# A change to a kernel

A Trainium2 kernel in raw Bass. Each change is traced through the code before it is run; then its result is given, and at the end why.

## The inputs

From the reference program:

~~~python
D_MODEL = 1024
BATCH = 1
SEQ = 512
DEPTH = 2
N_EVEN = (DEPTH + 1) // 2
N_ODD = DEPTH // 2
A_HEADS = 8
HEAD_DIM = 64
A_WIDTH = A_HEADS * HEAD_DIM
ATTN_BLOCK = 128
B_WIDTH = D_MODEL // 2
B_BLOCKS = 8
B_BLOCK_DIM = B_WIDTH // B_BLOCKS
CONV_WIDTH = 4
RG_C = 8.0
IN_AB = 3 * A_WIDTH + A_HEADS + 2 * B_WIDTH
C_WIDTH = 2 * D_MODEL
C_GROUPS = 8
C_GROUP_DIM = C_WIDTH // C_GROUPS
C_CHUNK = 128
MEM_LEN = 256
X_HEADS = 4
X_HEAD_DIM = D_MODEL // X_HEADS
N_GROUPS = 4
EXPERTS_PER_GROUP = 8
N_EXPERTS = N_GROUPS * EXPERTS_PER_GROUP
TOP_K = 2
D_EXPERT = D_MODEL // 2
EPS = 1e-6
kernel_name = "hybrid_fox_rglru_gmlp_hmoe"
~~~

The reference program's inputs, by name, type and shape:

~~~text
x: float32 [1, 512, 1024]
mem: float32 [1, 256, 1024]
norm_mix: float32 [2, 1024]
norm_cross: float32 [2, 1024]
norm_mem: float32 [2, 1024]
norm_ffn: float32 [2, 1024]
ab_w_in: float32 [1, 1024, 2568]
ab_f_bias: float32 [1, 8]
ab_q_gain: float32 [1, 64]
ab_k_gain: float32 [1, 64]
ab_conv_w: float32 [1, 4, 512]
ab_conv_b: float32 [1, 512]
ab_wa: float32 [1, 8, 64, 64]
ab_ba: float32 [1, 512]
ab_wx: float32 [1, 8, 64, 64]
ab_bx: float32 [1, 512]
ab_lambda: float32 [1, 512]
ab_w_out: float32 [1, 1024, 1024]
c_w_in: float32 [1, 1024, 4096]
c_b_in: float32 [1, 4096]
c_v_gain: float32 [1, 2048]
c_w_s: float32 [1, 8, 128, 128]
c_b_s: float32 [1, 8, 128]
c_w_out: float32 [1, 2048, 1024]
x_wq: float32 [2, 1024, 1024]
x_wkv: float32 [2, 1024, 2048]
x_wo: float32 [2, 1024, 1024]
x_q_gain: float32 [2, 256]
x_k_gain: float32 [2, 256]
moe_wg: float32 [2, 1024, 4]
moe_bg: float32 [2, 4]
moe_we: float32 [2, 1024, 32]
moe_be: float32 [2, 32]
moe_w_gate: float32 [2, 32, 1024, 512]
moe_w_up: float32 [2, 32, 1024, 512]
moe_w_down: float32 [2, 32, 512, 1024]
~~~

## The kernel

This version passes the check below. Parts that the changes do not touch are left out, as marked.

~~~python
from contextlib import ExitStack
import concourse.bass as bass
from concourse import mybir
F32 = mybir.dt.float32
F32R = mybir.dt.float32r
U32 = mybir.dt.uint32
I32 = mybir.dt.int32
ACT = mybir.ActivationFunctionType
ALU = mybir.AluOpType
AX = mybir.AxisListType
P = 128
D = 1024
KD = D // P
T = 512
TM = T // P
# ... lines 16 to 23 left out
X_HEADS, X_DIM = 4, 256
A_W = A_HEADS * A_DIM
B_W = 512
CONV = 4
RG_C = 8.0
C_W = 2048
C_GROUPS, C_DIM = 8, 256
GROUPS, PER_GROUP = 4, 8
EXPERTS = GROUPS * PER_GROUP
FE = 512
KF = FE // P
SLOTS = 64
CAP = 56
PASSES = -(-T // CAP)
BIG = 1e30
PAIRS = EXPERTS // 2
BATCHES = PAIRS // 2
STAGES = 6
OVER = 26
GATE, UP, TURN, Y, GATHER, MIX, SEL = 0, 1, 2, 3, 5, 6, 5
FIRST_BANKS = (GATHER, Y, MIX + 1, TURN)
LAST_MIX = ((6, 7, 5, 1), (2, 4, 3, 0))
# ... lines 46 to 53 stand in the diff
THIN = (KD - 1) * 2 * ROUTES + ROUTES + P
STEPS = 4
def dense_plan():
    plan, unit = {}, 0
    for layer in range(LAYERS):
        dense = ([("in", 10), ("out", 4)] if layer % 2 == 0 else [("cin", 16), ("cout", 8)])
        for name, units in dense + [("kv", 6), ("xq", 4), ("kv3", 2), ("xo", 4)]:
            plan[name, layer] = (unit, units)
            unit += units
        plan["moe", layer] = (unit, EXPERTS * 6)
        unit += EXPERTS * 6
    return plan
PLAN = dense_plan()
def filled(b):
    return SLOTS if b < 2 else CAP
# ... lines 69 to 83 stand in the diff
    return where, nth, prev
SLOT, NTH_LOAD, USED_BY = ring_plan()
STEP0 = {}
_steps = 0
for _key, (_u, _n) in PLAN.items():
    if _key[0] != "moe":
        STEP0[_key] = _steps
        _steps += STEPS * _n
def steps_of(name):
    return 16 if name == "cout" else 8
def first_step(name, layer, c):
    return STEP0["kv3", layer] if (name, c) == ("kv", 3) else STEP0[name, layer] + steps_of(name) * c
def round_plan():
    names, half = [], {}
    for l in range(LAYERS):
        names += [("nmix", l, m) for m in range(TM)]
        if l % 2 == 0:
            fox = [(("f", l, 0), 0), (("in", l, 0), 1), (("in", l, 1), 0), (("in", l, 2), 1), (("cT", l, 0), 0),
                   (("qT", l, 0), 0), (("kT", l, 0), 0), (("in", l, 3), 1)]
            fox += [(("top", l, r), 0) for r in range(4)] + [(("in", l, 4), 0)]
# ... lines 104 to 123 left out
        names += [("route", l, 0), ("logits", l, 0), ("rank", l, 0), ("total", l, 0)]
        half["route", l, 0] = 0
    nth, used = {}, [0, 0]
    last = 1
    for name in names:
        half.setdefault(name, 1 - last)
        last = half[name]
        nth[name] = used[last]
        used[last] += 1
    return {name: i for i, name in enumerate(names)}, half, nth
# ... lines 134 to 137 left out
PLAIN = {}
for _name in ROUND:
    if _name[0] not in DENSE and _name[0] != "mix":
        PLAIN[_name] = len(PLAIN)
# ... lines 142 to 146 left out
for _name, _parts, _shape in (("fbias", A_HEADS, (1,)), ("qg", A_DIM, (1,)), ("kg", A_DIM, (1,)),
# ... lines 148 to 150 left out
                              ("rbias", P, (LAYERS, GROUPS + EXPERTS))):
# ... lines 152 to 156 left out
def program(nc, A, out):
    ctx = ExitStack()
    with ctx:
# ... lines 160 to 166 left out
        def sb(name, shape, dt=F32, over=None, skip=0):
            if over is None:
                off = at[0]
                at[0] += -(-width(shape) // 32) * 32
            else:
                off = spot[over][0] + skip
                assert skip + width(shape) <= spot[over][1], (name, over)
            spot[name] = (off, width(shape))
            return nc.alloc_sbuf_tensor_at(name, shape, dt, offset=off)
        def sem(name):
            return ctx.enter_context(nc.semaphore(name))
        x = sb("x", [P, TM, D])
        ring = sb("ring", [P, RING, UNIT])
# ... lines 180 to 182 left out
        slot6 = sb("slot6", [P, UNIT], over="split_buf")
        acts = sb("acts", [P, 8192])
        ah = sb("ah", [P, KD, T], F32R, over="acts")
        al = sb("al", [P, KD, T], F32R, over="acts", skip=16384)
        nat = sb("nat", [P, 2, D])
        slot7 = sb("slot7", [P, UNIT], over="nat")
        gain = sb("gain", [P, 2, D])
        slot8 = sb("slot8", [P, UNIT], over="gain")
        ident = sb("ident", [P, P])
        before = sb("before", [P, P], F32R)
# ... lines 193 to 197 left out
        ids = sb("ids", [P, EXPERTS])
        fold = sb("fold", [2 * ROUTES, ROUTES])
        halfp = sb("halfp", [P, 32])
        onecol = sb("onecol", [P, 1])
        ss = sb("ss", [P, 32])
        rstd = sb("rstd", [P, 32])
        norms = sb("norms", [P, 4, 3, TM])
        mean, vnorm, rnorm, epsn = (norms[:, j, :, :] for j in range(4))
        gcols = sb("gcols", [P, 3 * LAYERS * KD])
        rx = sb("rx", [P, TM])
        xms = sb("xms", [P, 2, TM])
        xrs = sb("xrs", [P, TM])
        grow = sb("grow", [P, LAYERS, KD])
        nmax = sb("nmax", [P, 32])
        rsum = sb("rsum", [P, 32])
        rinv = sb("rinv", [P, 32])
        work = sb("work", [P, 2048])
        slot9 = sb("slot9", [P, UNIT], over="work")
        extra = sb("extra", [P, 16384])
        small = sb("small", [P, PACKED])
        assert at[0] <= nc.sbuf_usable_end, (at[0], nc.sbuf_usable_end)
# ... lines 219 to 224 stand in the diff
            if len(shape) == 2:
                v = v.rearrange("p (a b) -> p a b", b=shape[1])
            return v
        fbias = sm("fbias")
        convw, convb, bab, bxb, lam = sm("convw"), sm("convb"), sm("bab"), sm("bxb"), sm("lam")
        xqg, xkg, gcol, ub, vg, rbias = sm("xqg"), sm("xkg"), sm("gcol"), sm("ub"), sm("vg"), sm("rbias")
        qkg = sb("qkg", [P, 2])
# ... lines 232 to 238 stand in the diff
        rrow = sb("rrow", [P, T], over="thin_w")
        assert at[0] <= nc.sbuf_usable_end, (at[0], nc.sbuf_usable_end)
        E = 1024
        qT = sb("qT", [P, A_PAIRS, T], over="extra", skip=0)
        kT = sb("kT", [P, A_PAIRS, T], over="extra", skip=8 * E)
        qTr = sb("qTr", [P, A_PAIRS, T], F32R, over="extra", skip=16 * E)
        kTr = sb("kTr", [P, A_PAIRS, T], F32R, over="extra", skip=24 * E)
        v0 = sb("v0", [P, TM, A_W], over="extra", skip=32 * E)
        xbT = sb("xbT", [P, 4, T], over="extra", skip=40 * E)
        gbT = sb("gbT", [P, 4, T], over="extra", skip=48 * E)
        kn = sb("kn", [P, TM, A_W], over="extra", skip=56 * E)
        pt0 = sb("pt0", [P, PT_COLS], over="acts", skip=8 * E)
        pt1 = sb("pt1", [P, PT_COLS], over="acts", skip=24 * E)
        pt2 = sb("pt2", [P, PT_COLS], over="nat")
        pt3 = sb("pt3", [P, PT_COLS], over="extra", skip=56 * E)
        negcr = sb("negcr", [P, T], F32R, over="nat", skip=5 * E)
        negm = sb("negm", [P, T], F32R, over="extra", skip=61 * E)
        ov = sb("ov", [P, 2, T], over="work", skip=4096)
        osum = sb("osum", [P, T], over="work")
# ... lines 258 to 263 left out
        negc = sb("negc", [A_HEADS, T], over="work")
        zf = sb("zf", [A_HEADS, T], over="work", skip=2048)
        ef = sb("ef", [A_HEADS, T], over="work", skip=4096)
        assert at[0] <= nc.sbuf_usable_end, (at[0], nc.sbuf_usable_end)
        v1 = sb("v1", [P, TM, C_W], over="extra", skip=0)
        uT = sb("uT", [P, 16, T], over="extra", skip=32 * E)
        gh = sb("gh", [P, 16, T], F32R, over="acts")
        gl = sb("gl", [P, 16, T], F32R, over="extra", skip=32 * E)
        vbias = sb("vbias", [P, 2048], over="nat")
        wsT = sb("wsT", [P, C_GROUPS, P], over="wblk")
        wsn = sb("wsn", [P, C_GROUPS, P], over="acts", skip=28 * E)
        bs = sb("bs", [P, C_GROUPS, P], over="work", skip=4096)
        gt = sb("gt", [P, 2, T], over="work")
        vjunk = sb("vjunk", [P, T], over="extra", skip=36 * E)
        mem = sb("mem", [P, MM, D], over="nat")
        mem_junk = sb("mem_junk", [P, D], over="wblk")
        mh = sb("mh", [P, KD, MEM], F32R, over="extra", skip=0)
        ml = sb("ml", [P, KD, MEM], F32R, over="extra", skip=8 * E)
        xkn = sb("xkn", [P, MM, D], over="extra", skip=24 * E)
        xkT = sb("xkT", [P, KD, MEM], over="extra", skip=32 * E)
        xv = sb("xv", [P, MM, D], over="extra", skip=40 * E)
# ... lines 285 to 310 stand in the diff
        te = sb("te", [P, 2, TM, 2], over="extra", skip=11 * E + 128)
        tew = sb("tew", [P, 2, TM, 4], F32R, over="extra", skip=11 * E + 192)
        xg = sb("xg", [P, 2, KD, 4 * SLOTS], over="extra", skip=12 * E)
        yh = sb("yh", [P, D], F32R, over="acts", skip=0)
        yl = sb("yl", [P, D], F32R, over="acts", skip=4 * E)
        selT = sb("selT", [P, 2, T], F32R, over="acts", skip=8 * E)
        oh = sb("oh", [P, 2, TM, 4 * SLOTS], F32R, over="acts", skip=12 * E)
        sg = sb("sg", [P, FE], over="acts", skip=20 * E)
        hh = sb("hh", [P, FE], over="acts", skip=22 * E)
        hT = sb("hT", [P, KF, 2 * SLOTS], over="acts", skip=24 * E)
        tabw = sb("tabw", [P, EXPERTS, TM, 4], F32R, over="extra", skip=28 * E)
# ... lines 322 to 332 stand in the diff
        stage_used = sem("stage_used")
        consts_ready = sem("consts_ready")
        params = sem("params_loaded")
        x_loaded = [sem(f"x_loaded{m}") for m in range(TM)]
        squares = sem("squares")
        norm_rstd = sem("norm_rstd")
        var_ready, rstd_ready = sem("var_ready"), sem("rstd_ready")
        hi_ready = sem("hi_ready")
        sq_ready, sq_used = sem("sq_ready"), sem("sq_used")
        heads_ready = sem("heads_ready")
        res_added = sem("res_added")
        out_stored = sem("out_stored")
        S = {n: sem(n) for n in (
            "small_loaded0 small_loaded1 small_loaded2 small_hi small_lo "
            "f_z f_e f_ln negc_ready v_ready xb_ready sp_e sp_ln xc_ready rg_sig rg_l rg_exp rg_var "
            "rg_sqrt rec_ready rec_hi rec_lo gate_ready "
            "rows_clear c_rows fs_done fe_done fo_done fo_copied fo_ready fo_hi fo_lo q_turned q_out s_done mx_done p_done pn_done pt_done pt_copied o_done o_hi o_copied "
            "gains_loaded gains_loaded2 gains_turned gains_ready f_scaled k_rounded k_copied gb_scaled u_scaled u_out blocks_loaded mem_loaded spatial_done v_pre v_out vbias_loaded bs_loaded v_scaled ws_loaded ws_masked ws_turned wsT_ready gt_ready gt_hi gt_lo "
            "g_sub g_exp e_sub e_exp cnt_ready tab_ready "
            "small_scaled x_half xt_turned xt_hi xt_lo half_squares x_rstd xn_hi xn_lo xn_low tabw_ready lg_copied oh_tile oh_ready x_gathered xg_ready sel_done selT_ready slot_w wcol_ready silu_done "
            "h_ready hT_done hT_ready yh_ready y_split mixed y_added half_down half_mixed half_out"
        ).split()}
        over_full = [sem(f"over_full{l}") for l in range(LAYERS)]
        over_step = [sem(f"over_step{l}") for l in range(LAYERS)]
        chain, achain, pchain = sem("dve_chain"), sem("act_chain"), sem("pool_chain")
        settled = sem("settled")
# ... lines 359 to 371 left out
                      "out": (A["ab_w_out"][0], 512 * c),
                      "cin": (A["c_w_in"][0], 512 * ((c + 4) % 8)),
                      "kv": (A["x_wkv"][l], 512 * c),
                      "kv3": (A["x_wkv"][l], 512 * 3),
                      "xq": (A["x_wq"][l], 512 * c),
                      "xo": (A["x_wo"][l], 512 * c)}[name]
            k0 = 4 * ((u + 1) % 2) if name == "out" else 4 * (u % 2)
            return kcols(w, col, 512)[:, k0:k0 + 4], 512
        def row_bcast(v, n):
            return v.rearrange("(a n) -> a n", a=1).to_broadcast([P, n])
        def expert_unit(l, q, j):
            stage, p = divmod(j, 2)
            if stage < 4:
                w = A["moe_w_gate" if stage < 2 else "moe_w_up"]
                src = w[l][bass.ds(q * 2 + p, 1)].rearrange("a (p k) f -> p (a k) f", p=P)
                return src[:, 4 * (stage % 2):4 * (stage % 2) + 4], 512
            src = A["moe_w_down"][l][bass.ds(q * 2 + p, 1)].rearrange("a (p k) f -> p (a k) f", p=P)
            return src[:, 2 * (stage - 4):2 * (stage - 4) + 2], 1024
        def units_before(unit):
            dense = sum(min(max(unit - u, 0), n) for (name, _), (u, n) in PLAN.items() if name != "moe")
# ... lines 392 to 398 stand in the diff
        def by_row(v):
            return v.rearrange("p (c k) -> p k c", k=KD)
        def half_by_row(v, c):
            return by_row(v)[:, :, 64 * c:64 * (c + 1)]
        def half_row(v, c):
            return v.rearrange("p (k c) -> p k c", k=KD)[:, :, 64 * c:64 * (c + 1)]
        def after(eng, s, n):
            if not isinstance(n, int) or n > 0:
                eng.wait_ge(s, n)
        def nats_upto(kind, l):
            done = NORMS[:NORMS.index((kind, l)) + 1]
            return sum(MM if k == "mem" else TM for k, _ in done)
        def settle(eng):
            eng.sem_inc(settled, 1)
        def first_bank(name):
            return 4 * HALF[name] + (TURN_BANK[name[:2]][name[2]] if name[:2] in TURN_BANK else 0)
        def round_done(eng, name):
            if name[0] in DENSE:
                eng.wait_ge(w_used, first_step(*name) + steps_of(name[0]))
            else:
                eng.wait_ge(acc_done, PLAIN[name] + 1)
# ... lines 420 to 438 left out
        def split_hi(act, pos, upto):
            for t in range(pos, upto):
                unit, s = unit_of_step(t)
# ... lines 442 to 444 left out
                if s == 0:
                    act.wait_ge(ring_full[SLOT[unit]], 16 * NTH_LOAD[unit])
                after(act, w_used, t - STAGE + 1)
                act.activation(wh[:, t % STAGE, :], ring[:, SLOT[unit], 512 * s:512 * (s + 1)],
                               ACT.Copy, **({} if g is None else dict(scale=g))).then_inc(wh_ready, 1)
            return max(pos, upto)
        def split_lo(dve, pos, upto):
            for t in range(pos, upto):
                unit, s = unit_of_step(t)
                dve.wait_ge(wh_ready, t + 1)
                g = gain_of_step(t)
                if g is None:
                    dve.tensor_tensor(wl[:, t % STAGE, :], ring[:, SLOT[unit], 512 * s:512 * (s + 1)],
                                      wh[:, t % STAGE, :].bitcast(F32), ALU.subtract).then_inc(wl_ready, 1)
                else:
                    dve.scalar_tensor_tensor(out=wl[:, t % STAGE, :], in0=ring[:, SLOT[unit], 512 * s:512 * (s + 1)], scalar=g,
# ... lines 461 to 469 left out
        items_x = [(h, i) for h in range(X_HEADS) for i in range(TM)]
        N_ITEMS = len(items_x)
# ... lines 472 to 477 left out
        def fox_scores(u):
            return 4 + 2 * (u % 2)
        def fox_out(g):
            return 2 * (g % 2)
        @block.sync
        def _(sp):
            def free_slot(unit, l):
                user = USED_BY[unit]
                if user is not None:
                    dense, moe = units_before(user + 1)
                    if dense > units_before(user)[0]:
                        sp.wait_ge(wl_ready, STEPS * dense)
                    else:
                        sp.wait_ge(stage_used, (moe + 1) // 2)
                elif SLOT[unit] == RING:
                    sp.wait_ge(w_used, STEPS * units_before(unit)[0])
                elif SLOT[unit] == RING + 1:
                    sp.wait_ge(acc_done, PLAIN["nmem", l, MM - 1] + 1)
                    sp.wait_ge(squares, nats_upto("mem", l))
# ... lines 497 to 506 stand in the diff
                sp.dma_start(slot(u, cols), src).then_inc(ring_full[SLOT[u]], 16)
            sp.dma_start(x[:, 0, :], x_in[:, 0, :]).then_inc(x_loaded[0], 16)
            load_dense("in", 0, 0)
            for m in range(1, TM):
                sp.dma_start(x[:, m, :], x_in[:, m, :]).then_inc(x_loaded[m], 16)
            for (name, l), (u0, n) in PLAN.items():
                if name != "moe":
                    for u in range(u0 + (1 if name in ("in", "cin") else 0), u0 + n):
                        load_dense(name, l, u)
                    continue
                for q in range(PAIRS):
                    for j in range(2 * STAGES):
                        u = u0 + 2 * STAGES * q + j
                        free_slot(u, l)
                        src, cols = expert_unit(l, q, j)
                        sp.dma_start(slot(u, cols), src).then_inc(ring_full[SLOT[u]], 16)
                if l + 1 < LAYERS:
                    load_dense("cin", l + 1, PLAN["cin", l + 1][0])
                sp.wait_ge(S["tab_ready"], l + 1)
                n = sp.value_load(mosti[0:1, 0:1], min_val=0, max_val=T)
                with sp.If(n > CAP):
                    with sp.Fori(1, PASSES) as c:
                        with sp.If(n > c * CAP):
                            sp.wait_ge(stage_used, STAGES * PAIRS * (l + 1))
                            with sp.Fori(0, PAIRS) as e:
                                for part, k in enumerate((0, 10, 12)):
                                    sp.wait_ge(over_step[l], c * (OVER * PAIRS) + e * OVER + (1 - OVER * PAIRS + k))
                                    for j in range(4):
                                        src, cols = expert_unit(l, e, 4 * part + j)
                                        sp.dma_start(slot(u0 + OVER_AT[j], cols), src).then_inc(over_full[l], 16)
                            sp.wait_ge(over_step[l], c * (OVER * PAIRS) + 1)
                            settle(sp)
                        sp.nop()
                sp.nop()
            for m in range(TM):
                sp.wait_ge(S["half_out"], TM * (LAYERS - 1) + m + 1)
                sp.dma_start(x_out[:, m, 0:512], x[:, m, 0:512]).then_inc(out_stored, 16)
            sp.wait_ge(out_stored, 2 * 16 * TM)
        @block.tensor
        def _(pe):
# ... lines 547 to 588 left out
            def norm_T(kind, l, tiles):
                for m in tiles:
# ... lines 591 to 607 left out
                    mm.then_inc(acc_done, 1)
# ... lines 609 to 621 left out
            def thin_f(l):
                b = begin(("f", l, 0))
                pe.wait_ge(S["small_lo"], 1)
# ... lines 625 to 631 left out
                norm_row(l, b + 1).then_inc(acc_done, 1)
# ... lines 633 to 643 left out
            def first_turns(l):
                begin(("route", l, 0))
                for m in range(TM):
                    x_turn(l, 0, m)
            def routing(l):
# ... lines 649 to 656 left out
                pe.wait_ge(S["small_lo"], l + 2)
# ... lines 658 to 666 left out
                products(1, 1, (2, 4)).then_inc(acc_done, 1)
                b = begin(("logits", l, 0))
                for m in range(TM):
                    if m < TM - 1:
                        pe.wait_ge(S["lg_copied"], (TM - 1) * l + m + 1)
                    else:
                        wait_taken(pe, ("route", l, 0))
                    mm = pe.matmul(ps[:, b, m * P:m * P + ROUTES], lgT[:, m * P:(m + 1) * P], fold[:, :], start=True, stop=True)
                mm.then_inc(acc_done, 1)
# ... lines 676 to 678 left out
                flat = cnt[:, :, :].rearrange("p m e -> p (m e)")
                mm = pe.matmul(ps[:, b, 0:TM * EXPERTS], before[:, :], flat, start=True, stop=False)
                for m in range(1, TM):
                    mm = pe.matmul(ps[:, b, m * EXPERTS:TM * EXPERTS], ones[:, :], flat[:, 0:(TM - m) * EXPERTS],
                                   start=False, stop=(m == TM - 1))
                mm.then_inc(acc_done, 1)
                b = begin(("total", l, 0))
                for m in range(TM):
                    mm = pe.matmul(ps[:, b, 0:EXPERTS], ones[:, :], cnt[:, m, :], start=(m == 0), stop=(m == TM - 1))
                mm.then_inc(acc_done, 1)
                idle_products(first_bank(("rank", l, 0)) + 2, 5)
            def fox(l):
                def c_turn():
# ... lines 692 to 696 left out
                    mm.then_inc(acc_done, 1)
                def heads_turn(name, src, n):
# ... lines 699 to 703 left out
                    mm.then_inc(acc_done, 1)
                def row_of(h):
                    return identr[:, h:h + 1].to_broadcast([P, P])
                def tops(r):
                    def run():
# ... lines 709 to 724 left out
                        mm.then_inc(acc_done, 1)
                    return run
                def m_turn():
# ... lines 728 to 732 left out
                    mm.then_inc(acc_done, 1)
# ... lines 734 to 769 left out
                for g in range(2):
# ... lines 771 to 773 left out
                    mm.then_inc(acc_done, 1)
# ... lines 775 to 788 left out
            def gmlp(l):
                pe.wait_ge(S["y_added"], TM * PAIRS * l)
                def row():
                    b = begin(("rrow", l, 0))
                    norm_row(l, b).then_inc(acc_done, 1)
# ... lines 794 to 821 left out
            def cross(l):
# ... lines 823 to 827 left out
                def k_turn(r):
                    def run():
# ... lines 830 to 835 left out
                        mm.then_inc(acc_done, 1)
# ... lines 837 to 839 left out
                t0, h0, q0 = N_ITEMS * l, X_HEADS * l, KD * l
# ... lines 841 to 857 left out
                def transposes(n):
# ... lines 859 to 864 left out
                    mm.then_inc(S["pt_done"], 1)
                def values(h):
# ... lines 867 to 874 left out
                    mm.then_inc(S["o_done"], 1)
# ... lines 876 to 886 left out
                for n in range(N_ITEMS):
                    if n + SCORES < N_ITEMS:
                        scores(n + SCORES)
                    if n + 1 < N_ITEMS:
# ... lines 891 to 897 left out
                def first():
                    pe.wait_ge(S["p_done"], t0 + N_ITEMS)
                    heads_out(0)()
                def last_values():
                    values(X_HEADS - 1)
                    heads_out(1)()
                dense("xo", l, 0, ah, al, between={0: first, 1: lambda: transposes(N_ITEMS - 1), 2: last_values, 4: heads_out(2),
# ... lines 905 to 960 left out
            def experts(l):
                u0 = PLAN["moe", l][0]
# ... lines 963 to 965 left out
                def unit(q, stage, p):
                    return u0 + 2 * STAGES * q + 2 * stage + p
                def loaded(q, stage):
                    for p in range(2):
                        u = unit(q, stage, p)
                        pe.wait_ge(ring_full[SLOT[u]], 16 * NTH_LOAD[u])
                    return lambda p: slot(unit(q, stage, p), 512 if stage < 4 else 1024)
# ... lines 973 to 1011 left out
                def do_slots(q):
# ... lines 1013 to 1015 left out
                    elif q == 0:
# ... lines 1017 to 1032 left out
                def do_hidden(q, bank, part):
# ... lines 1034 to 1037 left out
                    elif part == 0:
# ... lines 1039 to 1110 left out
                pe.wait_ge(S["tab_ready"], l + 1)
                n = pe.value_load(mosti[0:1, 0:1], min_val=0, max_val=T)
                pair(PAIRS - 1)
                with pe.If(n > CAP):
                    pe.wait_ge(S["y_added"], TM * PAIRS * (l + 1))
                    with pe.Fori(1, PASSES) as c:
                        with pe.If(n > c * CAP):
                            with pe.Fori(0, PAIRS) as e:
# ... lines 1119 to 1134 left out
                                hidden_in(GATE, 0, 0, 0, lambda p: slot(u0 + OVER_AT[p], 512))
                                hidden_in(GATE, 0, 0, 1, lambda p: slot(u0 + OVER_AT[2 + p], 512)).then_inc(over_step[l], 1)
                                pe.wait_ge(over_step[l], at_(11))
                                fetched(1)
                                hidden_in(UP, 0, 0, 0, lambda p: slot(u0 + OVER_AT[p], 512))
                                hidden_in(UP, 0, 0, 1, lambda p: slot(u0 + OVER_AT[2 + p], 512)).then_inc(over_step[l], 1)
# ... lines 1141 to 1144 left out
                                down(0, lambda p: slot(u0 + OVER_AT[p], 1024))
                                down(1, lambda p: slot(u0 + OVER_AT[2 + p], 1024)).then_inc(over_step[l], 1)
# ... lines 1147 to 1170 left out
        def _(act):
# ... lines 1172 to 1186 left out
            def tile_square(kind, src, m, throwaway):
# ... lines 1188 to 1190 left out
                act.activation(throwaway[:, :], src[:, m, :], ACT.Square, scale=float(D) ** -0.5,
                               accum_out=mean[:, i, m:m + 1]).then_inc(squares, 1)
            def x_square(event, m):
                act.wait_ge(res_added, TM * event + m + 1)
                tile_square("cross", x, m, junk)
            def x_square_after_experts(l, m):
                act.wait_ge(S["y_added"], TM * (PAIRS * (l + 1) - 1) + m + 1)
                tile_square("mix", x, m, junk)
# ... lines 1199 to 1208 left out
            def mem_squares(l):
                act.wait_ge(S["mem_loaded"], 16 * (l + 1))
                for m in range(MM):
                    tile_square("mem", mem, m, mem_junk if l % 2 == 0 else junk)
            sqs = [0]
            def head_squares(name, tiles, dim):
                b = round_done(act, name)
                for m in (range(tiles) if type(tiles) is int else tiles):
                    after(act, sq_used, sqs[0] - 1)
                    act.activation(sq[:, sqs[0] % 2, :], ps[:, b + m, :], ACT.Square,
                                   scale=float(dim) ** -0.5).then_inc(sq_ready, 1)
                    sqs[0] += 1
            def copy_out(name, dst, tiles, kind):
                b = round_done(act, name)
                act.wait_ge(norm_rstd, nats_upto(kind, name[1]))
                for m in tiles:
                    kw = dict(scale=rnorm[:, KINDS.index(kind), m:m + 1])
# ... lines 1226 to 1228 left out
            def fox(l, square):
                act.wait_ge(consts_ready, 2)
                act.wait_ge(S["f_scaled"], 1)
                act.activation(thin_view(0)[:, :, 0:A_HEADS], wsmall[:, :, 0:A_HEADS], ACT.Copy)\
# ... lines 1233 to 1246 left out
                def q_round():
                    b = round_done(act, ("qT", l, 0))
                    for g in range(A_PAIRS):
                        act.activation(qTr[:, g, :], ps[:, b + g, :], ACT.Copy, scale=qg[:, :])
                def q_out():
                    b = round_done(act, ("qT", l, 0))
                    for g in range(A_PAIRS):
                        ins = act.activation(qT[:, g, :], ps[:, b + g, :], ACT.Copy, scale=qg[:, :])
# ... lines 1255 to 1257 left out
                def k_copy():
                    b = round_done(act, ("kT", l, 0))
                    act.wait_ge(S["k_rounded"], 1)
                    for g in range(A_PAIRS):
                        ins = act.activation(kT[:, g, :], ps[:, b + g, :], ACT.Copy, scale=kg[:, :])
# ... lines 1263 to 1277 left out
                for g, (dst, bias) in enumerate(((xbT, bab), (iT, bxb))):
                    b = round_done(act, ("rg", l, g))
                    for m in range(4):
                        ins = act.activation(dst[:, m, :], ps[:, b + m, :], ACT.Tanh, bias=bias[:, m:m + 1], scale=0.5)
                    ins.then_inc(took(("rg", l, g)), 1)
                def decay(m):
                    def run():
# ... lines 1285 to 1288 left out
                        act.activation(tanhs[:, m % 2, :], xbT[:, m, :], ACT.Tanh, scale=-1.0).then_inc(S["rg_exp"], 1)
# ... lines 1290 to 1323 left out
            def gmlp(l, square):
                def v_part(c, m):
                    def run():
# ... lines 1327 to 1329 left out
                        act.activation(vjunk[:, :], v1[:, m, c * 512:(c + 1) * 512], ACT.Square,
# ... lines 1331 to 1358 left out
            def cross(l):
# ... lines 1360 to 1369 left out
                t0, h0, q0 = N_ITEMS * l, X_HEADS * l, KD * l
                def turned(j):
                    act.wait_ge(S["q_turned"], q0 + j + 1)
                    act.activation(xqT[:, j, :], ps[:, Q_BANK[j], :], ACT.Copy, scale=xqg[:, l, j % 2:j % 2 + 1])\
# ... lines 1374 to 1384 left out
                def exps(n):
                    act.wait_ge(S["mx_done"], t0 + n + 1)
                    if n >= 4:
                        act.wait_ge(S["pt_done"], t0 + n - 3)
                    act.activation(prob[:, n % 4, :], ps[:, SCORE_BANK[n % SCORES], 0:MEM], ACT.Exp, bias=nmax[:, n:n + 1],
                                   accum_out=rsum[:, n:n + 1]).then_inc(S["p_done"], 1)
                def copies(n):
                    h, i = items_x[n]
                    act.wait_ge(S["pt_done"], t0 + n + 1)
                    if h >= 2:
                        act.wait_ge(S["o_done"], h0 + h - 1)
                    act.activation(ptX[h % 2][:, :, i * P:(i + 1) * P],
                                   ps[:, PT_BANK[n % 2], 0:MEM].rearrange("p (j n) -> p j n", n=P),
                                   ACT.Copy).then_inc(S["pt_copied"], 1)
                def output_hi(h, part):
                    act.wait_ge(S["o_done"], h0 + h + 1)
                    act.activation(ah[:, 2 * h + part, :], ps[:, O_BANK + part, :], ACT.Copy).then_inc(S["o_hi"], 1)
                def last_hi():
                    for part in range(2):
                        output_hi(X_HEADS - 1, part)
                for n in range(2):
                    exps(n)
                for n in range(N_ITEMS):
                    if n + 2 < N_ITEMS:
                        exps(n + 2)
                    copies(n)
                    if n % 2 and n < 8:
                        turned(4 + n // 2)
                    if n % TM in (1, 2) and n > 2:
                        output_hi(n // TM - 1, n % TM - 1)
                split(("xo", l), 0, {4: last_hi})
                split(("xo", l), 1, {4: lambda: small_hi(l)})
# ... lines 1417 to 1423 stand in the diff
                    bank = m if c == 0 else m % 3
                    act.activation(ah[:, 4 * c:4 * c + 4, m * P:(m + 1) * P],
                                   ps[:, bank, :].rearrange("p (k n) -> p k n", n=P), ACT.Copy).then_inc(S["xt_hi"], 1)
                for m in range(TM):
                    act.wait_ge(S["x_half"], TM * l + m + 1)
                    square(0, m)
                for m in range(TM):
                    high(0, m)
                for m in range(TM):
                    xn_high(0, m)
                act.wait_ge(res_added, TM * (2 * l + 1) + 1)
                square(1, 0)
                for m in range(3):
                    high(1, m)
                act.wait_ge(res_added, TM * (2 * l + 1) + 2)
                square(1, 1)
                high(1, 3)
                for m in range(2, TM):
                    square(1, m)
            def xn_high(c, m):
                act.activation(half_row(xnh[:, m, :], c), half_by_row(x[:, m, :], c), ACT.Copy).then_inc(S["xn_hi"], 1)
            def small_hi(l):
                act.wait_ge(S["small_scaled"], l + 1)
                act.activation(thin_view(0), wsmall[:, :, :], ACT.Copy).then_inc(S["small_hi"], 1)
            def silu():
                return act.activation(sg[:, :], ps[:, GATE, :], ACT.Silu, scale=wcol[:, 1:2])
# ... lines 1450 to 1455 left out
            def experts(l):
# ... lines 1457 to 1460 left out
                act.activation(gee[:, :, :], ge[:, :, :], ACT.Exp).then_inc(S["g_exp"], 1)
                act.wait_ge(S["e_sub"], l + 1)
                act.activation(ex[:, :, :], ed[:, :, :], ACT.Exp).then_inc(S["e_exp"], 1)
                def gathered(b, block, bank):
                    act.wait_ge(S["x_gathered"], 4 * (b0 + b) + block + 1)
                    for kk in range(2):
                        k = 2 * block + kk
                        n = filled(b)
                        ins = act.activation(by_expert(xg[:, b % 2, k, :], n), by_expert(ps[:, bank, kk * 256:(kk + 1) * 256], n),
                                             ACT.Copy, scale=grow[:, l, k:k + 1])
# ... lines 1471 to 1506 left out
                act.wait_ge(S["tab_ready"], l + 1)
                n = act.value_load(mosti[0:1, 0:1], min_val=0, max_val=T)
                pair(PAIRS - 1)
                with act.If(n > CAP):
                    with act.Fori(1, PASSES) as c:
                        with act.If(n > c * CAP):
                            with act.Fori(0, PAIRS) as e:
                                at_ = lambda k: c * (OVER * PAIRS) + e * OVER + (1 - OVER * PAIRS + k)
                                act.wait_ge(over_step[l], at_(4))
                                for k in range(KD):
                                    ins = act.activation(xg[:, 0, k, 0:P], ps[:, MIX + k // 4, k % 4 * P:(k % 4 + 1) * P],
                                                         ACT.Copy, scale=grow[:, l, k:k + 1])
# ... lines 1519 to 1533 left out
            for l in range(LAYERS):
                def x_tile(m):
                    if l == 0:
                        act.wait_ge(x_loaded[m], 16)
                        tile_square("mix", x, m, junk)
# ... lines 1539 to 1549 left out
        def _(dve):
# ... lines 1551 to 1606 left out
            def residual(name, cols, last, tiles=range(TM)):
                b = round_done(dve, name)
                c = name[2]
                for m in tiles:
                    xs = x[:, m, c * cols:(c + 1) * cols]
                    ins = dve.tensor_tensor(xs, ps[:, b + m, 0:cols], xs, ALU.add)
                    if last:
                        ins.then_inc(res_added, 1)
                if last and tiles[-1] == TM - 1:
                    dve.engine_nop().then_inc(took(name), 1)
                elif not last:
                    ins.then_inc(took(name), 1)
            def fox(l):
                dve.wait_ge(S["small_loaded0"], 16)
                dve.tensor_tensor(wsmall[:, :, 0:A_HEADS], wsmall[:, :, 0:A_HEADS],
                                  gcols[:, 0:KD].unsqueeze(2).to_broadcast([P, KD, A_HEADS]), ALU.mult).then_inc(S["f_scaled"], 1)
                dve.wait_ge(S["small_hi"], 1)
                dve.tensor_tensor(thin_view(1)[:, :, 0:A_HEADS], wsmall[:, :, 0:A_HEADS],
                                  thin_view(0)[:, :, 0:A_HEADS].bitcast(F32), ALU.subtract).then_inc(S["small_lo"], 1)
# ... lines 1626 to 1628 left out
                link(dve.tensor_scalar(qg[:, :], qg[:, :], float(A_DIM) ** -0.5, None, ALU.mult))
                link(dve.tensor_scalar(bab[:, :], bab[:, :], 0.5, None, ALU.mult))
                link(dve.tensor_scalar(bxb[:, :], bxb[:, :], 0.5, None, ALU.mult))
                link(dve.tensor_scalar(xqg[:, :, :], xqg[:, :, :], float(X_DIM) ** -0.5, None, ALU.mult))
# ... lines 1633 to 1849 left out
            def cross(l):
                last = ("out", l, 1, 512) if l % 2 == 0 else ("cout", l, 1, 512)
                args = (MM, 2, X_DIM)
                xkh = lambda c: lambda: head_scales(("kv", l, c), *args, lambda m: xkn[:, m, 512 * c:512 * (c + 1)])
                split(("kv", l), 0, {3 + m: (lambda m=m: residual(last[:3], last[3], True, (m,))) for m in range(TM)})
# ... lines 1855 to 1876 left out
                t0, h0 = N_ITEMS * l, X_HEADS * l
# ... lines 1878 to 1890 left out
                def last_lo():
                    for part in range(2):
                        output_lo(X_HEADS - 1, part)
                for n in range(SCORES):
                    maxima(n)
                for n in range(N_ITEMS):
                    normalise(n)
                    if n + SCORES < N_ITEMS:
# ... lines 1899 to 1902 left out
                def small_scale():
                    dve.wait_ge(S[f"small_loaded{l + 1}"], 32)
                    dve.tensor_tensor(wsmall[:, :, :], wsmall[:, :, :],
# ... lines 1906 to 1919 left out
                split(("xo", l), 1, {2: small_scale, 3: half_added, 6: lambda: small_lo(l)})
# ... lines 1921 to 1932 left out
                b = round_done(dve, ("route", l, 0)) + 3
                for m in range(TM):
                    ins = dve.tensor_copy(lgT[:, m * P:(m + 1) * P], ps[0:2 * ROUTES, b, m * P:(m + 1) * P])
                    ins.then_inc(S["lg_copied"] if m < TM - 1 else took(("route", l, 0)), 1)
            def tb(j):
                return tab[:, :, :, j].rearrange("p e m -> p m e")
            def small_lo(l):
                dve.wait_ge(S["small_hi"], l + 2)
                dve.tensor_tensor(thin_view(1), wsmall[:, :, :], thin_view(0).bitcast(F32), ALU.subtract)\
                   .then_inc(S["small_lo"], 1)
            def route(l):
                dve.tensor_copy(iotac[:, :], iota[:, :])
                b = round_done(dve, ("logits", l, 0))
                for m in range(TM):
                    dve.wait_ge(S["x_rstd"], TM * l + m + 1)
                    ins = dve.scalar_tensor_tensor(out=lg[:, m, :], in0=ps[:, b, m * P:m * P + ROUTES], scalar=xrs[:, m:m + 1],
# ... lines 1949 to 1952 left out
                link(dve.tensor_reduce(gmax[:, :], lg[:, :, 0:GROUPS], AX.X, ALU.max))
                link(dve.tensor_tensor(gbest[:, :, :], lg[:, :, 0:GROUPS], gmax[:, :].unsqueeze(2).to_broadcast(four),
                                       ALU.is_equal))
                link(dve.scalar_tensor_tensor(out=gcode[:, :, :], in0=gbest[:, :, :], scalar=float(2 * GROUPS),
                                              in1=ids[:, 0:GROUPS].unsqueeze(1).to_broadcast(four),
                                              op0=ALU.mult, op1=ALU.subtract))
                link(dve.tensor_reduce(gtop[:, :], gcode[:, :, :], AX.X, ALU.max))
                link(dve.tensor_tensor(goff[:, :, :], gtop[:, :].unsqueeze(2).to_broadcast(four), gcode[:, :, :], ALU.subtract))
                link(dve.scalar_tensor_tensor(out=emask[:, :, :].rearrange("p m (g j) -> p m g j", g=GROUPS),
                                              in0=goff[:, :, :].unsqueeze(3).to_broadcast([P, TM, GROUPS, PER_GROUP]),
                                              scalar=-2.5e37, in1=lg[:, :, GROUPS:ROUTES].rearrange("p m (g j) -> p m g j", g=GROUPS),
                                              op0=ALU.mult, op1=ALU.add))
                for m in range(TM):
                    ins = dve.max(em8[:, m, :], emask[:, m, :])
                link(ins)
                for m in range(TM):
                    ins = dve.max_index(ei8[:, m, :], em8[:, m, :], emask[:, m, :])
                link(ins)
                link(dve.tensor_copy(eid[:, :, :], ei8[:, :, 0:2]))
                both = [P, 2, TM, EXPERTS]
                link(dve.tensor_tensor(sel[:, :, :, :], ids[:, :].unsqueeze(1).unsqueeze(1).to_broadcast(both),
                                       eid[:, :, :].rearrange("p m j -> p j m").unsqueeze(3).to_broadcast(both), ALU.is_equal))
                dve.tensor_tensor(cnt[:, :, :], sel[:, 0, :, :], sel[:, 1, :, :], ALU.add).then_inc(S["cnt_ready"], 1)
                dve.tensor_tensor(ge[:, :, :], lg[:, :, 0:GROUPS], gmax[:, :].unsqueeze(2).to_broadcast(four),
                                  ALU.subtract).then_inc(S["g_sub"], 1)
                dve.tensor_tensor(ed[:, :, :], em8[:, :, 1:2], em8[:, :, 0:1], ALU.subtract).then_inc(S["e_sub"], 1)
                b = round_done(dve, ("rank", l, 0))
                dve.scalar_tensor_tensor(out=tb(0), in0=ps[:, b, 0:TM * EXPERTS].rearrange("p (m e) -> p m e", e=EXPERTS),
                                         scalar=1.0, in1=cnt[:, :, :].bitcast(F32), op0=ALU.add, op1=ALU.mult)\
                   .then_inc(took(("rank", l, 0)), 1)
                wait_taken(dve, ("rank", l, 0))
            def token_weights(l):
                dve.wait_ge(S["g_exp"], l + 1)
                link(dve.tensor_reduce(gw[:, :, 0], gee[:, :, :], AX.X, ALU.add))
                link(dve.reciprocal(gw[:, :, :], gw[:, :, :]))
                dve.wait_ge(S["e_exp"], l + 1)
                link(dve.tensor_scalar(w01[:, :, 0:1], ex[:, :, :], 1.0, None, ALU.add))
                link(dve.reciprocal(w01[:, :, 0:1], w01[:, :, 0:1]))
                link(dve.tensor_tensor(gw[:, :, :], gw[:, :, :], xrs[:, :].unsqueeze(2), ALU.mult))
                link(dve.tensor_tensor(w01[:, :, 0:1], w01[:, :, 0:1], gw[:, :, :], ALU.mult))
                link(dve.tensor_tensor(w01[:, :, 1:2], w01[:, :, 0:1], ex[:, :, :], ALU.mult))
            def slot_table(l):
                full = [P, TM, EXPERTS]
                link(dve.tensor_tensor(rt1[:, :, :], sel[:, 0, :, :], w01[:, :, 0:1].to_broadcast(full), ALU.mult))
                link(dve.tensor_tensor(rt2[:, :, :], sel[:, 1, :, :], w01[:, :, 1:2].to_broadcast(full), ALU.mult))
                link(dve.tensor_tensor(tb(1), rt1[:, :, :], rt2[:, :, :], ALU.add))
                link(dve.tensor_copy(tabw[:, :, :, 0], tab[:, :, :, 1]))
                each = xrs[:, :].unsqueeze(1).to_broadcast([P, EXPERTS, TM])
# ... lines 2001 to 2004 left out
            def most_slots(l):
                b = round_done(dve, ("total", l, 0))
                link(dve.tensor_reduce(most[:, :], ps[:, b, 0:EXPERTS], AX.X, ALU.max))
# ... lines 2008 to 2010 left out
                dve.engine_nop().then_inc(S["tab_ready"], 1)
# ... lines 2012 to 2034 left out
            def experts(l):
# ... lines 2036 to 2110 left out
                with dve.If(n > CAP):
                    with dve.Fori(1, PASSES) as c:
                        with dve.If(n > c * CAP):
                            dve.tensor_scalar(iotac[:, :], iotac[:, :], float(CAP), None, ALU.add)
# ... lines 2115 to 2142 left out
            for l in range(LAYERS):
# ... lines 2144 to 2146 left out
                route(l)
                experts(l)
        @block.gpsimd
        def _(pool):
# ... lines 2151 to 2155 left out
            pool.dma_start(wsmall[:, :, 0:A_HEADS], kcols(A["ab_w_in"][0], 3 * A_W, A_HEADS)).then_inc(S["small_loaded0"], 16)
# ... lines 2157 to 2185 left out
            def constants():
# ... lines 2187 to 2197 left out
                link(pool.iota(ids[:, :], pattern=[[1, EXPERTS]], base=0, channel_multiplier=0,
# ... lines 2199 to 2205 left out
            for l in range(LAYERS):
# ... lines 2207 to 2239 left out
                pool.wait_ge(S["o_copied"], 2 * X_HEADS * (l + 1))
                pool.dma_start(wsmall[:, :, 0:GROUPS], A["moe_wg"][l].rearrange("(k p) n -> p k n", p=P))\
                    .then_inc(S[f"small_loaded{l + 1}"], 16)
                pool.dma_start(wsmall[:, :, GROUPS:36], A["moe_we"][l].rearrange("(k p) n -> p k n", p=P))\
                    .then_inc(S[f"small_loaded{l + 1}"], 16)
                pool.wait_ge(S["half_squares"], 2 * TM * l + TM)
# ... lines 2246 to 2248 left out
                for m in range(TM):
                    pool.wait_ge(S["half_squares"], 2 * TM * l + TM + m + 1)
                    link(pool.tensor_tensor(xrs[:, m:m + 1], xms[:, 0, m:m + 1], xms[:, 1, m:m + 1], ALU.add))
                    pool.tensor_tensor(xrs[:, m:m + 1], xrs[:, m:m + 1], halfp[:, 0:1], ALU.pow).then_inc(S["x_rstd"], 1)
                if l + 1 < LAYERS:
                    wait_taken(pool, ("route", l, 0))
# ... lines 2255 to 2289 left out
def kernel(**inputs):
# ... lines 2291 to 2295 left out
    out = nc.dram_tensor("out_x", (1, T, D), F32, kind="ExternalOutput").ap()
# ... lines 2297 to 2299 left out
~~~

## The check

Each version is built for the chip and then run in the instruction-level simulator with its race detector on. The run must end, and the outputs must be finite and agree with the reference within bounds. A version can fail by a data race, a semaphore race, a deadlock, NaN or inf, wrong values, a read of memory that it has not written, or a refusal by the build. The simulator fills memory that was never written with NaN and refuses most reads of bytes that still belong to an earlier tile.

## Change 1, to the kernel above

~~~diff
--- before.py
+++ after.py
@@ -46,8 +46,9 @@
 RING = 6
 MOE_RING = 11
 MOE_ORDER = (0, 1, 2, 3, 4, 5, 8, 6, 7, 9, 10)
-AHEAD = 5
-OVER_AT = (0, 1, 4, 5)
+AHEAD = 4
+ONCE = MOE_RING
+OVER_AT = (0, 1, 2, 3)
 UNIT = 2048
 STAGE = 3
 ROUTES = GROUPS + EXPERTS
@@ -69,15 +70,16 @@
 def by_expert(ap, n):
     return ap.rearrange("p (e s) -> p e s", s=SLOTS)[:, :, 0:n]
 def ring_plan():
-    where, nth, last, prev, loads = {}, {}, {}, {}, [0] * MOE_RING
+    where, nth, last, prev, loads = {}, {}, {}, {}, [0] * (MOE_RING + 1)
     for (name, layer), (u0, n) in PLAN.items():
         if name == "moe":
-            for s in range(RING, MOE_RING):
+            for s in range(RING, MOE_RING + 1):
                 last.pop(s, None)
         for unit in range(u0, u0 + n):
             s = (unit + AHEAD * layer) % RING
             if name == "moe":
-                s = MOE_ORDER[(unit - u0) % MOE_RING]
+                i = unit - u0
+                s = ONCE if i == MOE_RING else MOE_ORDER[(i - (i > MOE_RING)) % MOE_RING]
                 s = (u0 + AHEAD * layer + s) % RING if s < RING else s
             loads[s] += 1
             where[unit], nth[unit], prev[unit], last[s] = s, loads[s], last.get(s), unit
@@ -219,6 +221,7 @@
         junk = sb("junk", [P, D], over="work")
         prob = sb("prob", [P, 4, MEM], over="work")
         sq = sb("sq", [P, 2, 512], over="work", skip=4096)
+        half_junk = sb("half_junk", [P, 512], over="extra", skip=20 * 1024)
         def sm(name):
             lo, n, parts, shape = PACK[name]
             v = small[0:parts, lo:lo + n]
@@ -232,7 +235,7 @@
         qg, kg = qkg[:, 0:1], qkg[:, 1:2]
         lam2 = sb("lam2", [P, 4])
         spl = sb("spl", [P, 4])
-        wsmall = sb("wsmall", [P, KD, 36], over="work", skip=4096)
+        wsmall = sb("wsmall", [P, KD, 36], over="extra", skip=22 * 1024)
         gstage = sb("gstage", [LAYERS * KD, P], over="work", skip=7168)
         gstage2 = sb("gstage2", [2 * LAYERS * KD, P], over="work", skip=7680)
         thin_w = sb("thin_w", [P, THIN], F32R)
@@ -285,26 +288,26 @@
         xqT = sb("xqT", [P, KD, T], over="extra", skip=48 * E)
         xqn = sb("xqn", [P, TM, D], over="extra", skip=16 * E)
         ptX = [sb(f"ptX{h}", [P, MM, T], over="extra", skip=4 * h * E) for h in range(2)]
-        lg = sb("lg", [P, TM, 36], over="extra", skip=0)
-        gmax = sb("gmax", [P, TM], over="extra", skip=1 * E)
-        gbest = sb("gbest", [P, TM, 4], over="extra", skip=1 * E + 128)
-        gcode = sb("gcode", [P, TM, 4], over="extra", skip=1 * E + 256)
-        gtop = sb("gtop", [P, TM], over="extra", skip=1 * E + 384)
-        ge = sb("ge", [P, TM, 4], over="extra", skip=1 * E + 448)
-        gee = sb("gee", [P, TM, 4], over="extra", skip=1 * E + 512)
-        gw = sb("gw", [P, TM, 1], over="extra", skip=1 * E + 576)
-        goff = sb("goff", [P, TM, 4], over="extra", skip=1 * E + 640)
-        em8 = sb("em8", [P, TM, 8], over="extra", skip=1 * E + 832)
-        ei8 = sb("ei8", [P, TM, 8], U32, over="extra", skip=2 * E)
-        w01 = sb("w01", [P, TM, 2], over="extra", skip=2 * E + 128)
-        ed = sb("ed", [P, TM, 1], over="extra", skip=2 * E + 192)
-        ex = sb("ex", [P, TM, 1], over="extra", skip=2 * E + 256)
-        eid = sb("eid", [P, TM, 2], over="extra", skip=2 * E + 320)
-        emask = sb("emask", [P, TM, EXPERTS], over="extra", skip=3 * E)
-        sel = sb("sel", [P, 2, TM, EXPERTS], over="extra", skip=4 * E)
-        cnt = sb("cnt", [P, TM, EXPERTS], F32R, over="extra", skip=6 * E)
-        rt1 = sb("rt1", [P, TM, EXPERTS], over="extra", skip=7 * E)
-        rt2 = sb("rt2", [P, TM, EXPERTS], over="extra", skip=7 * E + 512)
+        lg = sb("lg", [P, TM, 36], over="extra", skip=20 * E)
+        gmax = sb("gmax", [P, TM], over="extra", skip=21 * E)
+        gbest = sb("gbest", [P, TM, 4], over="extra", skip=21 * E + 128)
+        gcode = sb("gcode", [P, TM, 4], over="extra", skip=21 * E + 256)
+        gtop = sb("gtop", [P, TM], over="extra", skip=21 * E + 384)
+        ge = sb("ge", [P, TM, 4], over="extra", skip=21 * E + 448)
+        gee = sb("gee", [P, TM, 4], over="extra", skip=21 * E + 512)
+        gw = sb("gw", [P, TM, 1], over="extra", skip=21 * E + 576)
+        goff = sb("goff", [P, TM, 4], over="extra", skip=21 * E + 640)
+        em8 = sb("em8", [P, TM, 8], over="extra", skip=21 * E + 832)
+        ei8 = sb("ei8", [P, TM, 8], U32, over="extra", skip=22 * E)
+        w01 = sb("w01", [P, TM, 2], over="extra", skip=22 * E + 128)
+        ed = sb("ed", [P, TM, 1], over="extra", skip=22 * E + 192)
+        ex = sb("ex", [P, TM, 1], over="extra", skip=22 * E + 256)
+        eid = sb("eid", [P, TM, 2], over="extra", skip=22 * E + 320)
+        emask = sb("emask", [P, TM, EXPERTS], over="extra", skip=23 * E)
+        sel = sb("sel", [P, 2, TM, EXPERTS], over="extra", skip=24 * E)
+        cnt = sb("cnt", [P, TM, EXPERTS], F32R, over="extra", skip=26 * E)
+        rt1 = sb("rt1", [P, TM, EXPERTS], over="extra", skip=27 * E)
+        rt2 = sb("rt2", [P, TM, EXPERTS], over="extra", skip=27 * E + 512)
         tab = sb("tab", [P, EXPERTS, TM, 2], over="extra", skip=9 * E)
         most = sb("most", [P, 1], over="extra", skip=11 * E)
         mosti = sb("mosti", [P, 1], I32, over="extra", skip=11 * E + 64)
@@ -322,11 +325,12 @@
         wcol = sb("wcol", [P, 2], over="acts", skip=26 * E)
         iotac = sb("iotac", [P, SLOTS], over="extra", skip=10 * E)
         slot10 = sb("slot10", [P, UNIT], over="extra")
+        slot11 = sb("slot11", [P, UNIT], over="acts")
         lgT = sb("lgT", [2 * ROUTES, T], over="extra", skip=12 * E)
         xnl = sb("xnl", [P, TM, D], F32R, over="extra", skip=32 * E)
         xnh = sb("xnh", [P, TM, D], F32R, over="extra", skip=48 * E)
         ps = ctx.enter_context(nc.psum_tensor("ps", [P, 8, 512], F32))
-        ring_full = [sem(f"ring_full{i}") for i in range(MOE_RING)]
+        ring_full = [sem(f"ring_full{i}") for i in range(MOE_RING + 1)]
         wh_ready, wl_ready, w_used = sem("wh_ready"), sem("wl_ready"), sem("w_used")
         acc_done = sem("acc_done")
         taken = [sem("taken0"), sem("taken1")]
@@ -392,7 +396,7 @@
             return dense, unit - dense
         def slot(unit, cols):
             s = SLOT[unit]
-            mine = ring[:, s, :] if s < RING else (slot6, slot7, slot8, slot9, slot10)[s - RING][:, :]
+            mine = ring[:, s, :] if s < RING else (slot6, slot7, slot8, slot9, slot10, slot11)[s - RING][:, :]
             return mine.rearrange("p (k n) -> p k n", n=cols)
         def thin_view(part):
             return thin_w[:, 0:KD * 2 * ROUTES].rearrange("p (k n) -> p k n", n=2 * ROUTES)[:, :, part * ROUTES:(part + 1) * ROUTES]
@@ -497,10 +501,11 @@
                 elif SLOT[unit] == RING + 2:
                     sp.wait_ge(S["rec_ready"], 4)
                 elif SLOT[unit] == RING + 3:
-                    sp.wait_ge(S["half_squares"], 2 * TM * (l + 1))
-                    sp.wait_ge(S["small_lo"], l + 2)
+                    sp.wait_ge(S["pt_done"], N_ITEMS * (l + 1))
                 elif SLOT[unit] == RING + 4:
-                    sp.wait_ge(S["tab_ready"], l + 1)
+                    sp.wait_ge(S["o_done"], X_HEADS * (l + 1))
+                elif SLOT[unit] == ONCE:
+                    sp.wait_ge(acc_done, PLAIN["route", l, 0] + 1)
             def load_dense(name, l, u):
                 free_slot(u, l)
                 src, cols = dense_unit(name, l, u - PLAN[name, l][0])
@@ -1417,7 +1422,7 @@
                 n = 2 * TM * l
                 def square(c, m):
                     after(act, S["half_squares"], n + TM * c + m)
-                    act.activation(junk[:, 0:512], x[:, m, 512 * c:512 * (c + 1)], ACT.Square, scale=float(D) ** -0.5,
+                    act.activation(half_junk[:, :], x[:, m, 512 * c:512 * (c + 1)], ACT.Square, scale=float(D) ** -0.5,
                                    accum_out=xms[:, c, m:m + 1]).then_inc(S["half_squares"], 1)
                 def high(c, m):
                     act.wait_ge(S["xt_turned"], n + TM * c + m + 1)
~~~

### Trace

1. The diff, hunk by hunk.
 - Constants: `AHEAD` 5 to 4, new `ONCE = MOE_RING` = 11, `OVER_AT` (0,1,4,5) to (0,1,2,3).
 - `ring_plan`: twelfth slot index 11, used by MoE unit 11 only; later units shift by one.
 - `half_junk`: `extra` bytes 20K, 2 KiB (skips count bytes: `E = 1024`, `qT` of 8 KiB at 0, `kT` at 8E).
 - `wsmall`: from `work`+4096 to `extra`+22K, 1152 bytes.
 - Router scratch `lg`..`rt2`: `extra` 0-8K to 20K-28K.
 - `slot11` over `acts` bytes 0-8K; one more `ring_full` semaphore; `slot()` tuple.
 - `free_slot`: slot 9 waits on `pt_done`, slot 10 on `o_done`, slot 11 on `acc_done` of `route`.
 - `square` writes `half_junk`.

2. Ring arithmetic. Units per MoE are 192, `STAGES*2` = 12 per pair, 16 pairs. Dense layer 0: 10+4+6+4+2+4 = 30, so u0 = 30. Layer 1: 222 + 16+8+6+4+2+4 = 262 = u0. Layer 0: base (30+0)%6 = 0. Old: 192 units mod 11, 192 = 17*11+5, the last units on orders 0..4. New: 191 sequenced units, 191 = 17*11+4, the last on orders 0..3, slots base+0..3. Layer 1 first dense unit 222: (222+4)%6 = 226%6 = 4. The MoE tail used slots 0..3, so the next is 4. That is what `AHEAD = 4` gives. Layer 1 MoE base: (262+4)%6 = 266%6 = 2, and the dense units before it continue 226..265, so the base follows on. Consistent.

3. `OVER_AT` uses unit u0+0..3, orders 0,1,2,3. Do the tail units occupy those slots, and are prefetches excluded? Last four units of layer 0 occupy base+0..3. After the loop `load_dense("cin", l+1, ...)` prefetches unit 222 into slot 4. The overflow passes overwrite u0+0..3, slots 0..3, with 4 untouched; the old 0,1,4,5 would hit slot 4. In the old plan the tail took 0..4 and cin slot 5... old unit 222: (222+5)%6 = 5, while old `OVER_AT` covered units 0,1,4,5 whose slots are 0,1,4,5. Under the old numbers slot 5 would be hit by the overflow.

4. That oddity is resolved by counting `MOE_ORDER`: slots 0..5 in order, so old unit 5 is slot 5 and the prefetched cin shares it. Does the old code then fail on overflow? With inputs where the maximum count stays at or below `CAP` 56 the branch is never taken; otherwise cin 0 would be overwritten. Recheck of the old tail: loads of unit 222 have `last[s]` set, so only ordering is known. The new choice is disjoint from slot 4 where it matters: layer 0 slots 0..3 against 4, and layer 1 has no prefetch. The new form is safe whichever way the branch goes. The PE waits on `over_step`, counts unchanged.

5. Unit 11 and `free_slot`. `last.pop` for 6..11; unit 11 has no user, so the branch `SLOT[unit] == ONCE` runs: wait `acc_done >= PLAIN["route"]+1`. It is issued after units 6..10, in order. Unit 11 is q=0, j=11: stage 5, p=1, a down slab with `cols` 1024, and `slot` reshapes 2048 floats to 2x1024. `loaded` reads `SLOT`, `NTH_LOAD`: 1 for layer 0, 2 for layer 1, and `ring_full[11]` is raised 16 per load. Later units' users: unit 12 takes order 0 with `USED_BY` unit u0+0, so `units_before(user+1)` gives moe = 1 and `stage_used >= 1`. Unit 22 (i=22, 21%11=10) goes to slot 10, user u0+10, moe 11, wait 6. Every user is earlier, so no cycle through the ring.

6. `slot11` over `acts` 0-8K. Who else uses `acts` there during experts? `yh` at `acts` 0-4K and `yl` at 4E-8E: both [P, D] F32R, 4 KiB each, so exactly the 8 KiB of `slot11`. `yh`, `yl` are written as expert outputs are split. Does the first write precede the read of unit 11? Unit 11 is pair 0's down projection, stage 5; Y of pair 0 needs both down stages, since the contraction over KF=4 blocks is split as `2*(stage-4)` in two halves. So `yh` for pair 0 is made from the finished sum in bank Y, after all PE reads of unit 11. The writer waits for that sum before reading PSUM, and its increment comes from the last down matmul, which reads `slot11`. MATMULs complete in program order, so the p=1 slab of stage 5 is finished too if it lies before that increment.

7. Could p=0's Y be split before p=1's slab is read? Pair p occupies rows of the same tile: `hT` is [P, KF, 2*SLOTS], and Y is one [P, D] bank pair with both experts on partition halves. `yh` is [P, D] for both. The waits in `down` are left out; a single `yh` tile per pair makes it likely that the split follows both.

8. `acts` before the load: `ah` occupies 0-16K, `al` 16-32K. Readers of `ah` late in the layer: `x_turn` results written by ACT `high` and read by PE in routing's `products`. `acc_done` of `route` comes from `products(1, 1, (2, 4))`, the last increment there. Writes to `ah` 0-8K were read by DVE for the low part as well; PE's products consume `al` after that, so the DVE reads precede it. `xn_high` reads `x`, not `ah`. `oh`, `selT`, `sg` start at 8E and above. Closed by the route round's increment.

9. Slot 9 on `work` bytes 0-8K waits now on `pt_done >= N_ITEMS*(l+1)`. Tenants include `prob` (4 KiB at 0), `sq` at 4096 (4 KiB), `junk` at 0, `gt`, `bs`, formerly `wsmall`, and `junk[:, 0:512]` in half squares. `prob` is read by the PE transposes, whose last increment is `pt_done` N_ITEMS. `sq` is for head norms of kv/xq, ahead of scores. Half squares moved to `half_junk`. In `x_square_after_experts`, `tile_square("mix", x, m, junk)` runs after the experts' `y_added`, so unit reads precede it. `normalise` writes `prob` before the transposes. `gstage` at 7168 is setup only. Is anything in `work` written between `pt_done` and experts? Printed `small_scale` and `small_lo` use `wsmall`. Closed.

10. Slot 10 on `extra` 0-8K waits on `o_done >= X_HEADS*(l+1)`. Tenants: `ptX` at 0-4K and 4-8K, read by `values`, whose last matmul raises `o_done`. `mh` at 0-8K is earlier. The router scratch has left. `tab` 9E, `iotac` 10E, `lgT` 12E lie outside. Closed.

11. `extra` 20K-28K new tenants against `xqn` (16E, [P,4,1024] = 16 KiB: 16-32K), `xkn` 24-32K, `xg` 12E: [P,2,8,256] = 16 KiB, 12-28K. `half_junk` 20-22K: `xqn` is read by the q turns, all before `xqT` is complete; `square(0, m)` follows `turned` for j up to 7 and `x_half`. `wsmall` at 22K: the pool DMA waits `o_copied >= 2*X_HEADS*(l+1)`, after all scores, hence after the turns.

12. Now `xg`: two buffers of 8 KiB, buffer 0 at 12-20K, buffer 1 at 20-28K. The router scratch `lg`, `sel`, `cnt`, `rt2` fills buffer 1, written by `gathered(1, ...)`. Is the last scratch reader ordered before it? DVE finishes `slot_table` and `tab_ready` on its queue; `oh` of batch 1 is built by DVE from `tab` after `slot_table`, and the gather matmul needs that `oh`. ACT's own read of `ge`, `ed` precedes. PE's read of `cnt` (`total`) precedes its gathers in order. `sel` is read only by DVE before `tab`. Closed by DVE order plus `x_gathered`.

13. `wsmall` in layer 0 at start: `small_loaded0` DMA at kernel start writes `extra` 22K, read by `f_scaled` and `thin_f` splits on DVE and ACT. `extra` 22K holds `qTr` (16-24K), first written by `q_round` after `qT`, behind `f` and the fox rounds; DVE's `small_lo` read precedes `f`, whose `acc_done` follows. Both reads end before. `gl`, `uT` at 32E do not touch it; `v1` is 0-32K, in layer 1. Layer 1's `wsmall` load waits on `o_copied`. `wsmall` (22-23.1K) against `ei8`, `w01` (22E..): `ei8` is written in `route` after `small_lo(l)` on the same DVE queue, and behind `logits`, which needs PE's `small_lo` wait. `lg` 20E against `half_junk`: `lg` waits `x_rstd`, which follows the half squares. Good.

14. Weighing. The riskiest accesses are `slot11` under `yh`/`yl`, which rests on the split following the whole of pair 0's down sum, and `xg` buffer 1 over the router scratch, closed by `oh` of batch 1 being built by DVE after `slot_table`. Ring counts agree in both layers. The left-out `down` and split lines carry some residual risk; nothing printed breaks. The forecast is a pass.

Verdict before the run: it passes the check (chance of passing: 77 in 100).

### Result

The version failed with a data race.

~~~text
RaceCondition: Single-core race (core 0)
WRITE(lg_146) without proper synchronization with prior op WRITE(half_junk_91) which is Activation instruction #325, but this WRITE is only synchronized with Activation instructions through #323.
Prior Instruction I-11756 : ACT Activation wait:S[half_squares]>=7 out=[dt.float32@half_junk_91_set:[[512, 128], [1, 512]], dt.float32@xms_78_set+7:[[8, 128], [1, 1]]] in=[dt.float32@x_49_set+3584:[[4096, 128], [1, 512]], 0, 0.03125, 0] func=ActivationFunctionType.Square  update:S[half_squares]++1
Current Instruction I-13948 : DVE TensorScalarPtr wait:S[x_rstd]>=1 out=[dt.float32@lg_146_set:[[144, 128], [1, 36]]] in=[dt.float32@ps_set+2048:[[4096, 128], [1, 36]], dt.float32@xrs_79_set:[[4, 128], [1, 1]], dt.float32@small_87_set+91:[[163, 128], [1, 36]]] op0=AluOpType.mult reverse0=False op1=AluOpType.add reverse1=False apply_transpose=False is_tensor_scalar_addr=False is_scalar_tensor_tensor=True is_tensor_tensor_scan=False negate_second_output=False 
~~~

## Trying a fix

The message sets the DVE write of `lg` against ACT's write of `half_junk` (I-11756). The prior instruction waits `half_squares>=7` and writes `xms+7`, so it is `square(1, 3)` of layer 0; the current one waits only `x_rstd>=1`. Pool's first `x_rstd` increment needs `2 * TM * l + TM + m + 1` = 5 half squares, while `square(1, 1)` to `square(1, 3)` may still run. The change put `half_junk` at `extra` 20K to 22K and `lg` at 20E, so they share bytes. Step 13 took one `x_rstd` for all the squares. The first `lg` write needs the fourth `x_rstd`, which counts all eight squares. `gmax` to `em8` lie in the same 2 KiB but follow `lg`. Changing the wait disturbs no address; moving `half_junk` could meet left-out tenants.

~~~diff
--- before.py
+++ after.py
@@ -1950,5 +1950,5 @@
                 b = round_done(dve, ("logits", l, 0))
                 for m in range(TM):
-                    dve.wait_ge(S["x_rstd"], TM * l + m + 1)
+                    dve.wait_ge(S["x_rstd"], TM * (l + 1))
                     ins = dve.scalar_tensor_tensor(out=lg[:, m, :], in0=ps[:, b, m * P:m * P + ROUTES], scalar=xrs[:, m:m + 1],
                                                    in1=rbias[:, l, :], op0=ALU.mult, op1=ALU.add)
~~~

With `TM * (l + 1)` the first `lg` write follows Pool's step for m = 3, which waits `half_squares` 8 in layer 0 and 16 in layer 1, so every `half_junk` write is ordered before it. No deadlock comes of it: the squares and Pool's powers need nothing from `lg`. No space or increment count changes. The remaining risk is a second fault hidden behind this one, in `slot11`, `xg` or a left-out tenant of `work`. Chance of passing: 80 in 100.

The patched version passed the check.

The run confirms that the longer wait closes the race and that no second fault shows; the patched version was not run on a chip. It cures the fault and keeps every hunk. It gives up the overlap of the first `lg` tiles with the last squares; separate bytes for `half_junk` would keep it. The try's "`square(1, 1)` to `square(1, 3)` may still run" holds of the first `x_rstd` increment alone; when `lg` is written, `square(1, 1)` is done, for it lies before the covered `high(1, 3)`.

## Why change 1 failed

The rule, from the message, is that each later write to the same bytes by another engine must be synchronised with the earlier one. The Trainium skill's architecture page calls unsynced concurrent access a real hazard. Before the change the squares wrote `junk` over `work` and `lg` sat at `extra` 0, so the per-tile waits had only `xms` and `xrs` to protect. On a chip a late square could overwrite `lg` and change routing; how often is not run.

The trace in hindsight. Step 13 went wrong. It named the very pair and closed it with "`lg` waits `x_rstd`, which follows the half squares. Good." That holds only of the last tile: `route` waited for `TM * l + m + 1` per tile, so for l = 0 the waits cover five squares, then six, seven and eight. The `logits` round does not make up the difference, because ACT issues `square(1, m)` for m = 2 and 3 after `high(1, 3)`. The patched version makes the step's sentence true from the first tile on.

Step 14 then ranked `slot11` and `xg` as the riskiest accesses and left out this overlap; its "nothing printed breaks" is false, for the waits of Pool and of `route` are both printed. The ring arithmetic of step 2 recounts correctly.

To carry over. When a throwaway output and later scratch are moved onto the same bytes, run every per-tile semaphore wait of the later writer and check that its first write to those bytes, not just its last, is ordered after the final throwaway write, by that wait or by another path.
